# Router logits in the cross phase: computed token-along-free with the router weights stationary, then turned back to token rows

A Trainium2 kernel in raw Bass, reviewed for correctness before it was run.

## The reference

~~~python
import jax, jax.numpy as jnp
from jax import lax
import numpy as np
D_MODEL = 1024
BATCH = 1
SEQ = 512
DEPTH = 1
MEM_LEN = 256
ATT_HEADS = 16
ATT_KV_HEADS = 4
ATT_HEAD_DIM = 64
WINDOW = 128
HG_HEADS = 8
HG_DK = 128
HG_DV = D_MODEL // HG_HEADS
HG_CHUNK = 64
X_HEADS = 4
X_HEAD_DIM = D_MODEL // X_HEADS
N_GROUPS = 4
EXPERTS_PER_GROUP = 8
N_EXPERTS = N_GROUPS * EXPERTS_PER_GROUP
TOP_K = 2
EXPERT_FF = 512
EPS = 1e-6
NEG_BIG = -1e30
F_FLOOR = 1e-30
ATT_Q = ATT_HEADS * ATT_HEAD_DIM
ATT_KV = ATT_KV_HEADS * ATT_HEAD_DIM
HG_K = HG_HEADS * HG_DK
HG_V = HG_HEADS * HG_DV
IN_WIDTHS = (ATT_Q, ATT_KV, ATT_KV, HG_K, HG_K, HG_V, HG_V, D_MODEL, D_MODEL)
P_IN = ATT_Q + 2 * ATT_KV + 2 * HG_K + 2 * HG_V + 2 * D_MODEL
kernel_name = "hybrid_swa_sink_hgrn2_gated_merge_hier_moe"
def rms_norm(x, g):
    xf = x.astype(jnp.float32)
    y = xf * lax.rsqrt(jnp.mean(xf * xf, axis=-1, keepdims=True) + EPS)
    return (y * g.astype(jnp.float32)).astype(x.dtype)
def sliding_window_attention(q, k, v, sinks):
    B, S = q.shape[0], q.shape[1]
    nb = S // WINDOW
    G = ATT_HEADS // ATT_KV_HEADS
    f32 = jnp.float32
    qb = q.reshape(B, nb, WINDOW, ATT_KV_HEADS, G, ATT_HEAD_DIM).astype(f32)
    kb = k.reshape(B, nb, WINDOW, ATT_KV_HEADS, ATT_HEAD_DIM).astype(f32)
    vb = v.reshape(B, nb, WINDOW, ATT_KV_HEADS, ATT_HEAD_DIM).astype(f32)
    def with_prev(t):
        prev = jnp.pad(t[:, :-1], ((0, 0), (1, 0), (0, 0), (0, 0), (0, 0)))
        return jnp.concatenate([prev, t], axis=2)
    kk, vv = with_prev(kb), with_prev(vb)
    s = jnp.einsum('bnqhgd,bnshd->bnhgqs', qb, kk) * (ATT_HEAD_DIM ** -0.5)
    qi = jnp.arange(WINDOW)[:, None]
    kj = jnp.arange(2 * WINDOW)[None, :]
    dist = qi + WINDOW - kj
    blk = jnp.arange(nb)[:, None, None]
    valid = (dist >= 0) & (dist < WINDOW) & ((blk > 0) | (kj >= WINDOW))
    s = jnp.where(valid[None, :, None, None], s, NEG_BIG)
    sink = sinks.astype(f32).reshape(ATT_KV_HEADS, G)[None, None, :, :, None, None]
    m = jnp.maximum(jnp.max(s, axis=-1, keepdims=True), sink)
    p = jnp.where(valid[None, :, None, None], jnp.exp(s - m), 0.0)
    denom = jnp.sum(p, axis=-1, keepdims=True) + jnp.exp(sink - m)
    o = jnp.einsum('bnhgqs,bnshd->bnqhgd', p / denom, vv)
    return o.reshape(B, S, ATT_Q)
def hgrn2_chunkwise(q, k, logf, v):
    B, S = q.shape[0], q.shape[1]
    nc = S // HG_CHUNK
    def to_chunks(t):
        return t.reshape(B, nc, HG_CHUNK, HG_HEADS, t.shape[-1]).transpose(1, 0, 3, 2, 4)
    causal = jnp.tril(jnp.ones((HG_CHUNK, HG_CHUNK), dtype=bool))
    def step(state, xs):
        qc, kc, gc, vc = xs
        b = jnp.cumsum(gc, axis=2)
        o_inter = jnp.einsum('bhtk,bhkv->bhtv', qc * jnp.exp(b), state)
        diff = b[:, :, :, None, :] - b[:, :, None, :, :]
        decay = jnp.where(causal[:, :, None], jnp.exp(jnp.minimum(diff, 0.0)), 0.0)
        a = jnp.einsum('bhtk,bhtsk,bhsk->bhts', qc, decay, kc)
        o_intra = jnp.einsum('bhts,bhsv->bhtv', a, vc)
        b_last = b[:, :, -1:, :]
        new_state = (jnp.exp(b_last[:, :, 0, :])[..., None] * state
                     + jnp.einsum('bhsk,bhsv->bhkv', kc * jnp.exp(jnp.minimum(b_last - b, 0.0)), vc))
        return new_state, o_inter + o_intra
    s0 = jnp.zeros((B, HG_HEADS, HG_DK, HG_DV), jnp.float32)
    _, o = lax.scan(step, s0, (to_chunks(q), to_chunks(k), to_chunks(logf), to_chunks(v)))
    return o.transpose(1, 0, 3, 2, 4).reshape(B, S, HG_HEADS, HG_DV)
def cross_attention(h, memn, w_q, w_kv, w_o):
    B, S = h.shape[0], h.shape[1]
    q = (h @ w_q).reshape(B, S, X_HEADS, X_HEAD_DIM)
    k, v = jnp.split(memn @ w_kv, 2, axis=-1)
    k = k.reshape(B, -1, X_HEADS, X_HEAD_DIM)
    v = v.reshape(B, -1, X_HEADS, X_HEAD_DIM)
    s = jnp.einsum('bqhd,bmhd->bhqm', q, k).astype(jnp.float32) * (X_HEAD_DIM ** -0.5)
    p = jax.nn.softmax(s, axis=-1)
    o = jnp.einsum('bhqm,bmhd->bqhd', p, v.astype(jnp.float32)).reshape(B, S, D_MODEL)
    return o.astype(h.dtype) @ w_o
def hierarchical_moe(h, w_router, b_router, w_gate_up, w_down):
    B, S, D = h.shape
    t = h.reshape(B * S, D)
    logits = (t @ w_router + b_router).astype(jnp.float32)
    g_prob = jax.nn.softmax(logits[:, :N_GROUPS], axis=-1)
    e_logits = logits[:, N_GROUPS:].reshape(-1, N_GROUPS, EXPERTS_PER_GROUP)
    g_top, g_idx = lax.top_k(g_prob, 1)
    e_in = jnp.take_along_axis(e_logits, g_idx[:, :, None], axis=1)[:, 0]
    e_top, e_idx = lax.top_k(e_in, TOP_K)
    e_w = jax.nn.softmax(e_top, axis=-1) * g_top
    eid = g_idx * EXPERTS_PER_GROUP + e_idx
    combine = jnp.sum(jax.nn.one_hot(eid, N_EXPERTS, dtype=jnp.float32) * e_w[..., None], axis=1)
    out = jnp.zeros((B * S, D), jnp.float32)
    for e in range(N_EXPERTS):
        gate, up = jnp.split(t @ w_gate_up[e], 2, axis=-1)
        y = (jax.nn.silu(gate) * up) @ w_down[e]
        out = out + combine[:, e:e + 1] * y.astype(jnp.float32)
    return out.astype(h.dtype).reshape(B, S, D)
def setup_inputs(seed: int = 0) -> dict:
    key = jax.random.key(seed)
    ks = jax.random.split(key, 20)
    n = jax.random.normal
    D = D_MODEL
    return {
        "x": n(ks[0], (BATCH, SEQ, D), jnp.float32),
        "mem": n(ks[1], (BATCH, MEM_LEN, D), jnp.float32),
        "mix_norm": 1.0 + 0.05 * n(ks[2], (DEPTH, D), jnp.float32),
        "w_in": n(ks[3], (DEPTH, D, P_IN), jnp.float32) * D ** -0.5,
        "b_in": 0.02 * n(ks[4], (DEPTH, P_IN), jnp.float32),
        "attn_sinks": 0.5 * n(ks[5], (DEPTH, ATT_HEADS), jnp.float32),
        "hg_lb_logits": 0.5 * n(ks[6], (DEPTH, HG_K), jnp.float32),
        "hg_out_norm": 1.0 + 0.05 * n(ks[7], (DEPTH, HG_DV), jnp.float32),
        "w_out": n(ks[8], (DEPTH, D, D), jnp.float32) * D ** -0.5,
        "cross_norm": 1.0 + 0.05 * n(ks[9], (DEPTH, D), jnp.float32),
        "mem_norm": 1.0 + 0.05 * n(ks[10], (D,), jnp.float32),
        "w_cq": n(ks[11], (DEPTH, D, D), jnp.float32) * D ** -0.5,
        "w_ckv": n(ks[12], (DEPTH, D, 2 * D), jnp.float32) * D ** -0.5,
        "w_co": n(ks[13], (DEPTH, D, D), jnp.float32) * D ** -0.5,
        "ffn_norm": 1.0 + 0.05 * n(ks[14], (DEPTH, D), jnp.float32),
        "w_router": n(ks[15], (DEPTH, D, N_GROUPS + N_EXPERTS), jnp.float32) * D ** -0.5,
        "b_router": 0.01 * n(ks[16], (DEPTH, N_GROUPS + N_EXPERTS), jnp.float32),
        "w_gate_up": n(ks[17], (DEPTH, N_EXPERTS, D, 2 * EXPERT_FF), jnp.float32) * D ** -0.5,
        "w_down": n(ks[18], (DEPTH, N_EXPERTS, EXPERT_FF, D), jnp.float32) * EXPERT_FF ** -0.5,
        "final_norm": 1.0 + 0.05 * n(ks[19], (D,), jnp.float32),
    }
def reference(x, mem, mix_norm, w_in, b_in, attn_sinks, hg_lb_logits, hg_out_norm, w_out,
              cross_norm, mem_norm, w_cq, w_ckv, w_co, ffn_norm, w_router, b_router,
              w_gate_up, w_down, final_norm):
    B, S = x.shape[0], x.shape[1]
    f32 = jnp.float32
    offs = [sum(IN_WIDTHS[:i + 1]) for i in range(len(IN_WIDTHS) - 1)]
    lb_soft = jax.nn.softmax(hg_lb_logits.astype(f32), axis=0)
    lb_all = jnp.cumsum(lb_soft, axis=0) - lb_soft[0]
    memn = rms_norm(mem, mem_norm)
    for l in range(DEPTH):
        h = rms_norm(x, mix_norm[l])
        proj = h @ w_in[l] + b_in[l]
        q_a, k_a, v_a, q_h, f_h, i_h, og_h, g_a, g_h = jnp.split(proj, offs, axis=-1)
        att = sliding_window_attention(
            q_a.reshape(B, S, ATT_HEADS, ATT_HEAD_DIM),
            k_a.reshape(B, S, ATT_KV_HEADS, ATT_HEAD_DIM),
            v_a.reshape(B, S, ATT_KV_HEADS, ATT_HEAD_DIM),
            attn_sinks[l])
        lb = lb_all[l].reshape(HG_HEADS, HG_DK)
        fpre = f_h.astype(f32).reshape(B, S, HG_HEADS, HG_DK)
        f_gate = lb + (1.0 - lb) * jax.nn.sigmoid(fpre)
        logf = jnp.log(jnp.maximum(f_gate, F_FLOOR))
        k_h = (1.0 - lb) * jax.nn.sigmoid(-fpre)
        qh = jax.nn.silu(q_h.astype(f32)).reshape(B, S, HG_HEADS, HG_DK)
        vh = i_h.astype(f32).reshape(B, S, HG_HEADS, HG_DV)
        o_h = hgrn2_chunkwise(qh, k_h, logf, vh)
        hg = rms_norm(o_h, hg_out_norm[l]).reshape(B, S, HG_V) * jax.nn.silu(og_h.astype(f32))
        mix = (jax.nn.sigmoid(g_a.astype(f32)) * att + jax.nn.sigmoid(g_h.astype(f32)) * hg).astype(x.dtype)
        x = x + mix @ w_out[l]
        x = x + cross_attention(rms_norm(x, cross_norm[l]), memn, w_cq[l], w_ckv[l], w_co[l])
        x = x + hierarchical_moe(rms_norm(x, ffn_norm[l]), w_router[l], b_router[l], w_gate_up[l], w_down[l])
    return rms_norm(x, final_norm)
_drawn_inputs = setup_inputs
def setup_inputs(seed=0):
    import zlib
    import numpy as np
    out = dict(_drawn_inputs(seed))
    spreads = {}
    factors = {'attn_sinks': 8.0,
     'cross_norm': 3.005,
     'mem_norm': 2.872,
     'ffn_norm': 2.717,
     'b_router': 6.891}
    for name, (base, spread) in spreads.items():
        noise = np.random.default_rng([zlib.crc32(name.encode()), seed]).standard_normal(out[name].shape)
        drawn = base * np.exp(spread * noise) if base else spread * noise
        out[name] = __import__('jax').numpy.asarray(drawn.astype(out[name].dtype))
    for name, factor in factors.items():
        out[name] = (out[name] * factor).astype(out[name].dtype)
    return out
~~~

## The kernel before

This version passed the check below.

Parts that the change does not touch are left out, as marked.

~~~python
import numpy as np
import concourse.bass as bass
from concourse import mybir
from concourse.alu_op_type import AluOpType as ALU
from contextlib import ExitStack
F32 = mybir.dt.float32
BF16 = mybir.dt.bfloat16
I32 = mybir.dt.int32
U32 = mybir.dt.uint32
ACT = mybir.ActivationFunctionType
AX = mybir.AxisListType
P = 128
SEQ, D, MEM = 512, 1024, 256
NT, MT, KC = SEQ // P, MEM // P, D // P
HEADS, KVH, HD = 16, 4, 64
NJ = 8
XH, XD = 4, 256
NG, EPG, NE, FF = 4, 8, 32, 512
EPS, NEG, FLOOR, BIG = 1e-6, -1e30, 1e-30, 1e38
LN_CUT = 2.0 ** -60
ATT_SCALE, X_SCALE = HD ** -0.5, XD ** -0.5
C_QA, C_KA, C_VA, C_QH, C_FH, C_IH, C_OG, C_GA, C_GH = 0, 1024, 1280, 1536, 2560, 3584, 4608, 5632, 6656
LN_EXP_SET = "natural_log_exp_and_others"
SLOTS = 64
NB = 7
WB = 3
LEVELS = 7
FAR_ROW = 2.0 ** 20
LATE = 2
EARLY, REST = 3, 512
SPLITS = NT * D // REST
PAIRS_OF = ((0, 1), (4, 6), (3, 5))
PAIR_AT = (0, 7, 15)
ITEMS = 22
VALUE_AT = 14
HALF_K, HALF_T = KC // 2, SEQ // 2
# ... lines 37 to 58 left out
def build_kernel(nc, x, mem, mix_norm, w_in, b_in, attn_sinks, hg_lb_logits, hg_out_norm, w_out, cross_norm,
                 mem_norm, w_cq, w_ckv, w_co, ffn_norm, w_router, b_router, w_gate_up, w_down, final_norm, out):
    with ExitStack() as whole:
        def sb(name, shape, dt=F32, ctx=whole):
            return ctx.enter_context(nc.sbuf_tensor(name, shape, dt))
        psum = [whole.enter_context(nc.psum_tensor(f"bank{i}", [P, 512], F32)) for i in range(8)]
# ... lines 65 to 89 left out
        weights_landed = {n: [whole.enter_context(nc.semaphore(f"{n}_landed{i}")) for i in range(WB)]
                          for n in ("gate_up_lo", "gate_up_hi", "down")}
        ring_landed = [whole.enter_context(nc.semaphore(f"ring_landed{q}")) for q in range(4)]
        mem_home, k_home = (nc.dram_tensor(n, (P, KC, MEM), F32, kind="Internal").ap() for n in ("mem_home", "k_home"))
        x_home = nc.dram_tensor("x_home", (P, NT, D), F32, kind="Internal").ap()
        x_away = whole.enter_context(nc.semaphore("x_away"))
        y_dram = nc.dram_tensor("expert_out", ((NE - LATE) * SLOTS, D), F32, kind="Internal").ap()
        x_kept = nc.dram_tensor("x_kept", (P, KC, SEQ), F32, kind="Internal").ap()
# ... lines 98 to 110 left out
        win_landed = [front_scope.enter_context(nc.semaphore(f"win_landed{i}")) for i in range(NB)]
# ... lines 112 to 130 left out
def setup_phase(nc, psum, v):
    g = v
    with ExitStack() as ctx:
        def sb(name, shape, dt=F32):
            return ctx.enter_context(nc.sbuf_tensor(name, shape, dt))
        def sem(name):
            return ctx.enter_context(nc.semaphore(name))
# ... lines 138 to 172 left out
        BLOCKS = KC + 4
        MEM_BANKS = (4, 5, 2, 3)
        @block.sync
        def _(sp):
# ... lines 177 to 186 left out
            sp.wait_ge(x_got, KC)
            sp.dma_start(g["x_kept"], x_t[:]).then_inc(x_spilled, 16)
            sp.wait_ge(mem_got, KC)
            sp.dma_start(g["mem_home"], mem_t[:]).then_inc(x_spilled, 16)
            cols = (C_FH, C_QH, C_IH, C_QA, C_OG, C_GA, C_GH)
            for q in (0, 1, 4, 6, 2, 3, 5):
                c = cols[q]
                sp.dma_start(g["slot_at"][q], columns(g["w_in"], 0, c)).then_inc(g["win_landed"][q], 16)
            sp.wait_ge(evac, KC)
            sp.dma_start(g["k_home"], k_mem).then_inc(x_spilled, 16)
            sp.wait_ge(x_spilled, 48)
        @block.scalar
        def _(act):
# ... lines 200 to 204 left out
            act.wait_ge(const, 8)
            def root(rows, n, cols, before):
                for t in range(n):
                    if before + t:
# ... lines 209 to 212 left out
                act.wait_ge(squared, before + n)
                act.activation(ln[:, cols], ss[:, cols], ACT.Ln, bias=g["eps"][:, 0:1]).then_inc(rooted, 1)
                act.wait_ge(rooted, 1 if before == 0 else 3)
                act.activation(r[:, cols], ln[:, cols], ACT.Exp, scale=-0.5).then_inc(rooted, 1)
            act.wait_ge(mem_landed, 16)
            root(mem_rows, MT, mem_cols, 0)
# ... lines 219 to 222 left out
            for k in range(KC):
                act.wait_ge(tr_x, k + 1)
                act.activation(x_t[:, k], psum[4 + k % 2][:], ACT.Copy).then_inc(x_got, 1)
        @block.gpsimd
        def _(pool):
# ... lines 228 to 270 left out
        def _(pe):
            def weights_in(n):
                pe.wait_ge(g["ring_landed"][n % 4], 16 * (n // 4 + 1))
                if n >= 4:
                    pe.wait_ge(evac, n - 3)
            def memory_keys(n):
                weights_in(n)
# ... lines 278 to 295 left out
            pe.wait_ge(rows_landed, 16 * len(row_loads))
            pe.transpose(psum[7][:, 0:101], small_rows[:], ident[0:101, 0:101]).then_inc(cols_tr, 1)
            memory_keys(0)
            spread_rstd(MT, 1)
# ... lines 300 to 324 left out
        def _(dve):
# ... lines 326 to 358 left out
            def keys_out(n):
                dve.wait_ge(mm_done, n + 1)
                dve.tensor_tensor(k_mem[:, n, :], psum[n % 4][:, 0:MEM], mem_rstd[:], ALU.mult).then_inc(evac, 1)
            keys_out(0)
            keys_out(1)
# ... lines 364 to 371 left out
            for q in range(2):
                n = KC + q
                dve.wait_ge(mm_done, n + 1)
                for u in range(2):
                    src = slice(u * HD, (u + 1) * HD)
                    for half in range(2):
                        last = dve.tensor_scalar(g["k_dup"][half * HD:(half + 1) * HD, 2 * q + u], psum[n % 4][src, :],
                                                 b[src, C_KA // P + q:C_KA // P + q + 1], None, ALU.add)
                last.then_inc(evac, 1)
            for q in range(2):
                n = KC + 2 + q
                dve.wait_ge(mm_done, n + 1)
                c = q * P
                dve.tensor_tensor(g["v_kv"][:, :, c:c + P], psum[n % 4][:].rearrange("p (t f) -> p t f", f=P),
                                  v_bias[:, c:c + P].unsqueeze(1).broadcast_to([P, NT, P]), ALU.add).then_inc(evac, 1)
def mixer_phase(nc, psum, g):
    ident, eps = g["ident"], g["eps"]
    with ExitStack() as ctx:
        def sb(name, shape, dt=F32, c=ctx):
            return c.enter_context(nc.sbuf_tensor(name, shape, dt))
        mix = g["mix"]
        with ExitStack() as inner:
            def t2(name, shape=(P, SEQ)):
                return [sb(f"{name}{i}", list(shape), c=inner) for i in range(2)]
            def sem(name):
                return inner.enter_context(nc.semaphore(name))
# ... lines 398 to 448 left out
            tile_no = {t: i for i, t in enumerate(tiles)}
            def halves(tile, h):
                v = tile[:].rearrange("p (b i) -> p b i", i=2 * h)
                return v[:, :, 0:h], v[:, :, h:2 * h]
            PROJ, MIX, BANKS_READ, Q_READ = 9, 22, 21, 15
# ... lines 454 to 472 left out
            def _(sp):
                win = g["w_in"][0].rearrange("(k p) f -> p k f", p=P)
                FREED = {0: 7, 1: None, 4: 14, 6: None, 2: 15, 5: 22, 3: None}
# ... lines 476 to 745 left out
            def _(act):
# ... lines 747 to 851 left out
                def memory_rows(n):
                    act.wait_ge(items, ITEMS * NJ + ITEMS + n + 1)
                    act.wait_ge(proj_done, NJ)
                    for t in range(MT):
                        rows = act.activation(g["v_mem"][:, t, n * P:(n + 1) * P], psum[n % 2][:, t * P:(t + 1) * P], ACT.Copy,
                                              scale=g["mem_r"][:, t:t + 1])
                    rows.then_inc(taken, 1)
                def decay(i, m, src):
                    act.wait_ge(dif, 8 * m + i + 1)
# ... lines 861 to 1094 left out
def cross_phase(nc, psum, g):
    ident, eps, mix = g["ident"], g["eps"], g["mix"]
    R = g["routing"]
    NR = NG + NE
    with ExitStack() as ctx:
        def sb(name, shape, dt=F32):
            return ctx.enter_context(nc.sbuf_tensor(name, shape, dt))
        def sem(name):
            return ctx.enter_context(nc.semaphore(name))
        def over(tile, width):
            return tile[:].rearrange("p k f -> p (k f)").rearrange("p (k t) -> p k t", t=width)
        x_t = sb("x_t", [P, KC, SEQ])
        h_rows, k_mem, v_mem, ring, x_rows = g["h_rows"], g["k_mem"], g["v_mem"], g["ring"], g["x_rows"]
        W1, W2 = g["weights"][1], g["weights"][2]
        W0 = g["weights"][0]
        hg, q_x, o_x = over(W1[0], SEQ), over(W1[1], SEQ), over(W2[2], SEQ)
        t_sums = [over(tile, HALF_T).rearrange("p (i k) t -> p i k t", i=4) for tile in (W0[0], W0[1], W1[0])]
        spare = over(W0[2], P)
        w_sums = [[spare[:, 12 * i + HALF_K * n:12 * i + HALF_K * (n + 1)] for n in range(3)] for i in range(2)]
        sq = o_x
        sc = [over(W2[0], MEM)[:, NT * i:NT * (i + 1)] for i in range(2)]
        pt = [over(W2[0], SEQ)[:, 2 * MT + MT * i:2 * MT + MT * (i + 1)] for i in range(2)]
        ln, r = sb("ln_c", [P, SEQ]), sb("r_c", [P, SEQ])
        mx, rs, den = (sb(n, [P, XH, NT]) for n in ("mx_c", "rs_c", "den_c"))
        w_r = sb("w_r", [P, KC, NR])
        gf_row = sb("gf_row", [P, D])
        squares, squares_v = r[:, 0:P], r[:, P:2 * P]
        ss = sb("ss_c", [P, NT, KC])
        mean_s, ln_s, r_s, a_s = (sb(n, [P, NT]) for n in ("mean_s", "ln_s", "r_s", "a_s"))
        ln_x, r_x, a_x, scale_x = (sb(n, [P, NT]) for n in ("ln_x", "r_x", "a_x", "scale_x"))
        PAIRS = KC // 2
        DENSE_ITEMS = 2 + 7 * (PAIRS - 1)
        TURNED = [0, 1] + [k for p in range(1, PAIRS) for k in (2 * p + 1, 2 * p)]
        def first_item(pair):
            return DENSE_ITEMS * (pair // PAIRS) + (2 + 7 * (pair % PAIRS - 1) if pair % PAIRS else 0)
        def items_of(pair):
            return first_item(pair + 1)
        def split_no(pair):
            return pair // PAIRS * (PAIRS - 1) + pair % PAIRS - 1
        landed = g["ring_landed"]
        mm_done, evac = sem("c_block_mm"), sem("c_block_read")
        hg_set, squared, sq_summed, mean_mm, rooted = (
            sem(n) for n in ("x_scaled", "x_squared", "squares_summed", "mean_mm", "rooted_c"))
        w_r_landed, x_back, gf_landed, w_r_set = sem("w_r_landed"), sem("x_back"), sem("gf_landed"), sem("w_r_scaled")
        scores, maxed, exped, normed, turned, rows, outs, taken = (
            sem(n) for n in ("x_scores", "x_max", "x_exp", "x_probs", "x_turned", "x_rows_s", "x_out", "x_taken"))
        x_steps = sem("x_steps")
        t_summed, w_summed = sem("token_sums"), sem("weight_sums")
        logits_mm, rt, r_exp, counts, back, back_got, back_got_v = (
            sem(n) for n in ("logits", "route_steps", "route_exp", "places", "turned_back", "x_rows_taken", "h_rows_taken"))
        sq_rows, root_s, scaled = sem("rows_squared"), sem("root_s"), sem("h_rows_scaled")
        consts = sem("route_consts")
        lg = ln[:, NT * NE:NT * NE + NT * NR].rearrange("p (t f) -> p t f", f=NR)
        gp, geq = sb("gp", [P, NT, NG]), sb("geq", [P, NT, NG])
        g1, m1, m2, t1 = (sb(n, [P, NT]) for n in ("g1", "m1", "m2", "t1"))
        e_in, eq, oh1, oh2 = (sb(n, [P, NT, EPG]) for n in ("e_in", "eq", "oh1", "oh2"))
        prod = r[:, 2 * P:3 * P].rearrange("p (t g e) -> p t g e", g=NG, e=EPG)
        sel1, sel2 = R["sel1"][:], R["sel2"][:]
        both = ln[:, 0:NT * NE].rearrange("p (t e) -> p t e", e=NE)
        rev = sb("rev", [P, EPG])
        ROUTE_EXP, ROUTE_CHOSEN = (3, 21), 24
        LOGITS = (psum[2], psum[3], psum[6], psum[7])
        block = ctx.enter_context(nc.Block())
        @block.sync
        def _(sp):
            def weights(pair):
                sp.wait_ge(mm_done, items_of(pair - 2))
                for n in (2 * pair, 2 * pair + 1):
                    src = columns((g["w_out"], g["w_cq"], g["w_co"])[n // KC], n % KC)
                    sp.dma_start(ring[:, n % 4], src).then_inc(landed[n % 4], 16)
            for pair in range(2, 6):
                weights(pair)
            load_chunk(sp, g, 0, 0, "gate_up_lo")
            for pair in range(6, 8):
                weights(pair)
            load_chunk(sp, g, 1, 1, "down")
            for pair in range(8, 10):
                weights(pair)
            load_chunk(sp, g, 0, 0, "gate_up_hi")
            sp.wait_ge(scores, XH)
            load_chunk(sp, g, 1, 1, "gate_up_hi")
            for pair in range(10, 12):
                weights(pair)
            load_chunk(sp, g, 2, 2, "gate_up_lo")
            sp.wait_ge(mm_done, items_of(3 * PAIRS - 1))
            load_chunk(sp, g, 1, 1, "gate_up_lo")
            sp.wait_ge(back_got, KC)
            sp.dma_start(g["x_home"], x_rows[:]).then_inc(g["x_away"], 16)
            load_chunk(sp, g, 0, 0, "down")
            load_chunk(sp, g, 2, 2, "gate_up_hi")
            load_chunk(sp, g, 2, 2, "down")
        @block.gpsimd
        def _(pool):
            pool.iota(rev[:], [[-1, EPG]], base=EPG, channel_multiplier=0,
                      allow_small_or_imprecise_dtypes=True).then_inc(consts, 1)
            def sums_of(pair):
                a, b = ring[:, 2 * pair % 4], ring[:, (2 * pair + 1) % 4]
                n = split_no(pair)
                s_1, s_2, s_4 = w_sums[pair % 2]
                low, high = slice(0, HALF_K), slice(HALF_K, KC)
                if pair >= 2:
                    pool.wait_ge(mm_done, items_of(pair - 2))
                for block in (2 * pair, 2 * pair + 1):
                    pool.wait_ge(landed[block % 4], 16 * (3 + block // 4 + 1))
                pool.tensor_tensor(s_1, b[:, low], b[:, high], ALU.add).then_inc(w_summed, 1)
                pool.wait_ge(w_summed, 4 * n + 1)
                pool.tensor_tensor(s_2, s_1, a[:, low], ALU.subtract).then_inc(w_summed, 1)
                pool.tensor_tensor(b[:, low], a[:, low], b[:, low], ALU.subtract).then_inc(w_summed, 1)
                pool.wait_ge(w_summed, 4 * n + 2)
                pool.tensor_tensor(s_4, a[:, high], s_2, ALU.subtract).then_inc(w_summed, 1)
            def add_squares(i):
                pool.wait_ge(squared, i + 1)
                if i > 1:
                    pool.wait_ge(sq_summed, i - 1)
                pool.tensor_tensor(sq[:, 0], sq[:, 0], sq[:, TURNED[i]], ALU.add).then_inc(sq_summed, 1)
            sums_of(1)
            add_squares(1)
# ... lines 1212 to 1217 left out
            for dense in range(1, 3):
                for pair in range(PAIRS * dense + 1, PAIRS * dense + PAIRS):
                    sums_of(pair)
        @block.tensor
        def _(pe):
            def block_in(n):
                pe.wait_ge(landed[n % 4], 16 * (3 + n // 4 + 1))
            def bank_of(item):
                if item >= 2:
                    pe.wait_ge(evac, item - 1)
                return psum[item % 2]
            def whole_ks(block, act, ks, first, last, order=range(KC), ready=None):
# ... lines 1230 to 1266 left out
            def head_scores(h):
                pe.wait_ge(evac, items_of(PAIRS + h))
                if h >= 1:
                    pe.wait_ge(exped, NT * h)
# ... lines 1271 to 1276 left out
            def turn_probs(h):
                pe.wait_ge(normed, h + 1)
                for m in range(MT):
                    if h:
                        pe.wait_ge(rows, MT * h - MT + m + 1)
                    for t in range(NT):
                        mm = pe.transpose(psum[4 + m][:, t * P:(t + 1) * P], sc[h % 2][:, t, m * P:(m + 1) * P],
                                          ident[:])
                    mm.then_inc(turned, 1)
            def values(h):
                pe.wait_ge(rows, MT * (h + 1))
                for c in range(2):
                    if h:
                        pe.wait_ge(taken, 2 * h - 2 + c + 1)
                    else:
                        pe.wait_ge(rooted, 1)
                    for m in range(MT):
                        mm = pe.matmul(psum[6 + c][:], v_mem[:, m, (2 * h + c) * P:(2 * h + c + 1) * P],
                                       pt[h % 2][:, m], start=(m == 0), stop=(m == MT - 1))
                    mm.then_inc(outs, 1)
            def route_rows(i):
                n = TURNED[i]
                pe.wait_ge(evac, items_of(2 * PAIRS + n // 2) - (1 if n >= 2 and n % 2 else 0))
                if i == 0:
                    pe.wait_ge(exped, NT * XH)
                    pe.wait_ge(taken, 2 * XH)
                    pe.wait_ge(w_r_set, 1)
                    pe.wait_ge(rows, MT * XH)
                if i >= 2:
                    pe.wait_ge(back_got, i - 1)
                for t in range(NT):
                    mm = pe.transpose(psum[4 + i % 2][:, t * P:(t + 1) * P], x_t[:, n, t * P:(t + 1) * P], ident[:])
                mm.then_inc(back, 1)
                for t in range(NT):
                    mm = pe.matmul(LOGITS[t][:, 0:NR], x_t[:, n, t * P:(t + 1) * P], w_r[:, n], start=(i == 0),
                                   stop=(i == KC - 1))
                mm.then_inc(logits_mm, 1)
            whole(0, mix)
            whole(1, mix)
            for pair in range(1, PAIRS):
                products(pair, mix, 0, 7)
            whole(KC, hg, TURNED, hg_set)
            pe.wait_ge(sq_summed, KC - 1)
            for t in range(NT):
                mm = pe.matmul(psum[6][:, t:t + 1], sq[:, 0, t * P:(t + 1) * P], g["mean_d"][:, 0:1], start=True, stop=True)
            mm.then_inc(mean_mm, 1)
            whole(KC + 1, hg)
            q = PAIRS + 1
            products(q, hg, 0, 3)
            head_scores(0)
            products(q, hg, 3, 7)
            turn_probs(0)
            products(q + 1, hg, 0, 4)
            values(0)
# ... lines 1331 to 1342 left out
            first, second = 2 * KC, 2 * KC + 1
            out = 2 * PAIRS
            block_in(first)
            bank_of(first_item(out))
            pe.wait_ge(taken, 4)
            whole_ks(first, o_x, sooner, 0, KC - 1)
            pe.wait_ge(taken, 6)
            whole_ks(first, o_x, early, 0, KC - 1)
            turn_probs(3)
            block_in(second)
            bank_of(first_item(out) + 1)
            whole_ks(second, o_x, sooner, 0, KC - 1)
            values(3)
            whole_ks(second, o_x, early, 0, KC - 1)
            pe.wait_ge(taken, 8)
            whole_ks(first, o_x, late, 0, KC - 1).then_inc(mm_done, 1)
            whole_ks(second, o_x, late, 0, KC - 1).then_inc(mm_done, 1)
            for pair in range(out + 1, out + PAIRS):
                done = 2 * (pair - out - 1)
                products(pair, o_x, 0, 2)
                route_rows(done)
                products(pair, o_x, 2, 5)
                route_rows(done + 1)
                products(pair, o_x, 5, 7)
            route_rows(KC - 2)
            route_rows(KC - 1)
            def keep_warm(n):
                for _ in range(n):
                    pe.matmul(psum[1][:], ident[:], x_t[:, 0], start=True, stop=True)
            keep_warm(9)
            pe.wait_ge(rt, ROUTE_CHOSEN)
            pe.matmul(psum[0][:, 0:NE], g["tri"][:], both[:, 0], start=True, stop=True)
            pe.matmul(psum[0][:, NE:NT * NE], g["tri"][:], both[:, 1:NT], start=True, stop=False)
            for u in range(NT - 1, 0, -1):
                mm = pe.matmul(psum[0][:, u * NE:NT * NE], g["ones"][:], both[:, 0:NT - u], start=False, stop=(u == 1))
            mm.then_inc(counts, 1)
            for u in range(NT):
                mm = pe.matmul(psum[2][:, 0:NE], g["ones"][:], both[:, u], start=(u == 0), stop=(u == NT - 1))
            mm.then_inc(counts, 1)
        @block.scalar
        def _(act):
            act.preload_act_table_set(LN_EXP_SET)
            act.dma_start(x_t[:], g["x_kept"]).then_inc(x_back, 16)
            act.dma_start(w_r[:], g["w_router"][0].rearrange("(k p) f -> p k f", p=P)).then_inc(w_r_landed, 16)
            act.dma_start(gf_row[:], g["ffn_norm"][0].partition_broadcast(P)).then_inc(gf_landed, 16)
            for i, k in enumerate(TURNED):
                act.wait_ge(evac, k + 1 if k < 2 else first_item(k // 2) + (6 if k % 2 else 7))
                act.activation(hg[:, k], x_t[:, k], ACT.Copy, scale=g["g_cross"][:, k:k + 1]).then_inc(hg_set, 1)
                act.activation(sq[:, k], x_t[:, k], ACT.Square).then_inc(squared, 1)
            act.wait_ge(mean_mm, 1)
            act.activation(ln_x[:], psum[6][:, 0:NT], ACT.Ln, bias=eps[:, 0:1]).then_inc(squared, 1)
# ... lines 1394 to 1396 left out
            for h in range(XH):
# ... lines 1398 to 1404 left out
                def rows_of(h):
                    for m in range(MT):
                        act.wait_ge(turned, MT * h + m + 1)
                        if h >= 2:
                            act.wait_ge(outs, 2 * (h - 1))
                        act.activation(pt[h % 2][:, m], psum[4 + m][:], ACT.Copy).then_inc(rows, 1)
                rows_of(h)
            squared_here = 0
            for i, n in enumerate(TURNED):
                act.wait_ge(back, i + 1)
                here = x_rows[:, :, n * P:(n + 1) * P]
# ... lines 1416 to 1425 left out
            act.wait_ge(root_s, 2)
            act.activation(r_s[:], ln_s[:], ACT.Exp, scale=-0.5).then_inc(root_s, 1)
            act.wait_ge(rt, 1)
            act.wait_ge(back_got_v, KC)
            for t in range(NT):
                act.activation(h_rows[:, t], h_rows[:, t], ACT.Copy, scale=r_s[:, t:t + 1]).then_inc(scaled, 1)
            act.wait_ge(rt, ROUTE_EXP[0])
            act.activation(gp[:], gp[:], ACT.Exp).then_inc(r_exp, 1)
# ... lines 1434 to 1436 left out
        def _(dve):
            def whole_out(block, k, dst, add):
                item = first_item(block // 2) + block % 2
                dve.wait_ge(mm_done, item + 1)
                if add:
                    dve.tensor_tensor(dst[:, k], dst[:, k], psum[item % 2][:], ALU.add).then_inc(evac, 1)
                else:
                    dve.tensor_copy(dst[:, k], psum[item % 2][:]).then_inc(evac, 1)
            def products_out(pair, dst, add, first=0, last=7):
                k = 2 * pair % KC
                low, high = slice(0, HALF_T), slice(HALF_T, SEQ)
                for i in range(first, last):
                    block, half, again = ((0, low, None), (0, low, 0), (1, low, None), (1, high, None), (1, high, 3),
# ... lines 1450 to 1453 left out
                    if again is not None:
                        dve.wait_ge(evac, first_item(pair) + again + 1)
                    if add or again is not None:
                        dve.tensor_tensor(here, here, bank, ALU.add).then_inc(evac, 1)
                    else:
                        dve.tensor_copy(here, bank).then_inc(evac, 1)
            def token_sums(dense, act, ks, last=True):
                quarter = token_quarters(act)
# ... lines 1462 to 1478 left out
                dve.tensor_tensor(t_sums[dense][:, 0], quarter[0][1], quarter[0][0], ALU.subtract).then_inc(t_summed, 1)
            st = Steps(dve, x_steps)
            def maxes(h):
                dve.wait_ge(scores, h + 1)
                for b in range(2):
                    st.did(dve.tensor_reduce(mx[:, h, 2 * b:2 * b + 2],
                                             psum[2 + b][:].rearrange("p (t m) -> p t m", m=MEM), AX.X, ALU.max))
                st.sync()
                dve.scalar_tensor_tensor(mx[:, h], mx[:, h], -1.0, scale_x[:], ALU.mult, ALU.mult).then_inc(maxed, 1)
            def probs(h):
                dve.wait_ge(exped, NT * (h + 1))
                st.link(dve.reciprocal(den[:, h], rs[:, h]))
                dve.tensor_tensor(sc[h % 2], sc[h % 2], den[:, h].unsqueeze(2).broadcast_to([P, NT, MEM]),
                                  ALU.mult).then_inc(normed, 1)
            def head_out(h):
                for c in range(2):
                    dve.wait_ge(outs, 2 * h + c + 1)
                    dve.tensor_copy(o_x[:, 2 * h + c], psum[6 + c][:]).then_inc(taken, 1)
            low_sum(0, mix)
            token_sums(0, mix, slice(0, HALF_K))
            dve.wait_ge(x_back, 16)
            for n in range(2):
                whole_out(n, n, x_t, True)
            for pair in range(1, PAIRS):
                products_out(pair, x_t, True)
            dve.wait_ge(hg_set, HALF_K)
            low_sum(1, hg)
            dve.wait_ge(hg_set, KC)
            token_sums(1, hg, slice(0, HALF_K))
            dve.wait_ge(w_r_landed, 16)
            dve.tensor_tensor(w_r[:], w_r[:], g["g_ffn"].unsqueeze(2).broadcast_to([P, KC, NR]), ALU.mult).then_inc(w_r_set, 1)
            whole_out(KC, 0, q_x, False)
            dve.wait_ge(squared, KC + 2)
            newton(dve, st, r_x[:], a_x[:], psum[6][:, 0:NT], eps[:, 0:1])
            dve.tensor_scalar(scale_x[:], r_x[:], X_SCALE, None, ALU.mult).then_inc(rooted, 1)
            dve.wait_ge(rooted, 1)
            whole_out(KC + 1, 1, q_x, False)
            q = PAIRS + 1
            products_out(q, q_x, False, 0, 3)
            maxes(0)
# ... lines 1519 to 1536 left out
            dve.wait_ge(taken, 6)
            low_sum(2, o_x)
            token_sums(2, o_x, slice(0, HALF_K // 2), last=False)
            head_out(3)
            dve.wait_ge(taken, 2 * XH)
            token_sums(2, o_x, slice(HALF_K // 2, HALF_K))
            dve.wait_ge(gf_landed, 16)
            def rows_scaled(i):
                n = TURNED[i]
                dve.wait_ge(back_got, i + 1)
                c = slice(n * P, (n + 1) * P)
                dve.tensor_tensor(h_rows[:, :, c], x_rows[:, :, c],
                                  gf_row[:, c].unsqueeze(1).broadcast_to([P, NT, P]), ALU.mult).then_inc(back_got_v, 1)
            out = 2 * PAIRS
            for n in range(2):
                whole_out(2 * KC + n, n, x_t, True)
            for pair in range(out + 1, out + PAIRS):
                done = 2 * (pair - out - 1)
                products_out(pair, x_t, True, 0, 3)
                rows_scaled(done)
                products_out(pair, x_t, True, 3, 6)
                rows_scaled(done + 1)
                products_out(pair, x_t, True, 6, 7)
            for i in range(KC - 2, KC):
                n = TURNED[i]
                dve.wait_ge(back_got, i + 1)
                for t in range(2, NT):
                    here = x_rows[:, t, n * P:(n + 1) * P]
                    st.link(dve.tensor_tensor_reduce(squares_v, here, here, 1.0 / D, 0.0, ALU.mult, ALU.add,
                                                     ss[:, t, n:n + 1]))
            dve.wait_ge(sq_rows, NT * KC - 4)
            dve.tensor_reduce(mean_s[:], ss[:], AX.X, ALU.add).then_inc(root_s, 1)
            rows_scaled(KC - 2)
            rows_scaled(KC - 1)
            dve.wait_ge(root_s, 3)
            newton(dve, st, r_s[:], a_s[:], mean_s[:], eps[:, 0:1])
            k = Steps(dve, rt)
            dve.wait_ge(logits_mm, KC)
            dve.wait_ge(consts, 1)
            for t in range(NT):
                last = dve.scalar_tensor_tensor(lg[:, t], LOGITS[t][:, 0:NR], r_s[:, t:t + 1], g["router_b"][:],
                                                ALU.mult, ALU.add)
            k.link(last)
            gl = lg[:, :, 0:NG]
            def bc(t, n):
                return t[:].unsqueeze(2).broadcast_to([P, NT, n])
            k.link(dve.tensor_reduce(g1[:], gl, AX.X, ALU.max))
            k.did(dve.tensor_tensor(gp[:], gl, bc(g1, NG), ALU.subtract))
            assert k.n == ROUTE_EXP[0]
            def first_max(one, values, top, n):
                k.link(dve.tensor_tensor(one, values, bc(top, n), ALU.is_equal))
                k.link(dve.tensor_tensor(one, one, rev[:, 0:n].unsqueeze(1).broadcast_to([P, NT, n]), ALU.mult))
                k.link(dve.tensor_reduce(t1[:], one, AX.X, ALU.max))
                k.link(dve.tensor_tensor(one, one, bc(t1, n), ALU.is_equal))
            first_max(geq[:], gl, g1, NG)
            grp = geq[:].unsqueeze(3).broadcast_to([P, NT, NG, EPG])
            k.link(dve.tensor_tensor(prod, lg[:, :, NG:].rearrange("p t (g e) -> p t g e", e=EPG), grp, ALU.mult))
            k.link(dve.tensor_reduce(e_in[:], prod.rearrange("p t g e -> p t e g"), AX.X, ALU.add))
            k.link(dve.tensor_reduce(m1[:], e_in[:], AX.X, ALU.max))
# ... lines 1596 to 1625 left out
CHUNKS = {"gate_up_lo": ("w_gate_up", 0, 0), "gate_up_hi": ("w_gate_up", 1, 1), "down": ("w_down", None, 2)}
# ... lines 1627 to 1641 left out
def expert_phase(nc, psum, g):
    ident, h_rows = g["ident"], g["h_rows"]
    R = g["routing"]
    y_dram = g["y_dram"]
    y_over = nc.dram_tensor("over_out", (NE * (SEQ - SLOTS), D), F32, kind="Internal").ap()
    FC = FF // P
    with ExitStack() as ctx:
        def sb(name, shape, dt=F32, c=ctx):
            return c.enter_context(nc.sbuf_tensor(name, shape, dt))
        def sem(name, c=ctx):
            return c.enter_context(nc.semaphore(name))
# ... lines 1653 to 1730 left out
        with ExitStack() as inner:
# ... lines 1732 to 1746 left out
            G, R_, U, Y, T = psum[0], psum[1], (psum[2], psum[3]), (psum[4], psum[5]), (psum[6], psum[7])
            PAIRS = NE // 2
# ... lines 1749 to 1751 left out
            FIRST, EACH, LOOPS = 8, 6, 3
# ... lines 1753 to 1776 left out
            def tensor_main(pe):
# ... lines 1778 to 1809 left out
                def turn(e, q, w, i, j):
# ... lines 1811 to 1829 left out
                    if isinstance(e, int) and e == 2:
                        pe.wait_ge(maxrow, 1)
                        pe.transpose(T[1][0:1, 0:P], longest_f[:], ident[:]).then_inc(maxrow_got, 1)
                over_experts(pe, turn)
                longest = over["longest"](pe)
# ... lines 1835 to 1837 left out
            def scalar_main(act):
# ... lines 1839 to 1847 left out
                def rows_out(e, q, i):
                    act.wait_ge(dn_mm, e + 1)
                    if isinstance(e, int) and e >= NE - LATE:
                        act.wait_ge(stored[1], 16 * (PAIRS - 1))
                        for n in range(2):
                            rows = slice((q ^ n) * SLOTS, (q ^ n) * SLOTS + SLOTS)
                            act.activation(late_yy[n][rows, :], Y[q][rows, :], ACT.Copy).then_inc(y_got if n else late_got, 1)
                        return
                    after(act, stored[q], 16 * i)
# ... lines 1857 to 1890 left out
                for q in range(2):
                    act.wait_ge(stored[q], 16 * (PAIRS - 1))
                longest = over["longest"](act)
                hidden_rows(NE - 1, 1)
                rows_out(NE - 1, 1, PAIRS - 1)
                return longest
            TABLE = 37
# ... lines 1898 to 2030 left out
def overflow_pass(nc, psum, g, v, ctx):
    R = g["routing"]
# ... lines 2033 to 2038 left out
    FC = FF // P
    PASSES = SEQ // SLOTS - 1
# ... lines 2041 to 2043 left out
    used = ctx.enter_context(nc.semaphore("over_steps"))
    LOADS = len(range(0, NE, WB))
    G, R_, U, Y, T = psum[0], psum[1], psum[2], psum[4], psum[6]
# ... lines 2047 to 2115 left out
def finish_phase(nc, psum, g, v, ctx):
    x_rows, eps, R = g["h_rows"], g["eps"], g["routing"]
    y_dram, y_stored = v["y_dram"], v["stored"]
    def sb(name, shape, dt=F32):
        return ctx.enter_context(nc.sbuf_tensor(name, shape, dt))
    def sem(name):
        return ctx.enter_context(nc.semaphore(name))
# ... lines 2123 to 2130 left out
    EARLY_ROWS = NE - LATE
    def sum_banks(t):
        return [psum[2 * t + n] for n in range(2)]
    def gpsimd_last(pool):
        def rows_of(table, rows):
            for t in range(NT):
                for y, row in zip((y1, y2), rows):
# ... lines 2138 to 2154 left out
    def sync_last(sp):
        for t in range(NT):
            sp.wait_ge(done, t + 1)
            sp.dma_start(g["out"][0].rearrange("(n p) d -> n p d", p=P)[t], y2[:, t]).then_inc(stored, 16)
        sp.wait_ge(stored, 16 * NT)
    def tensor_last(pe):
# ... lines 2161 to 2163 left out
        def own_rows(t):
            pe.wait_ge(summed, t + 1)
            for n, bank in enumerate(sum_banks(t)):
                pe.matmul(bank[:], g["ident"][:], x_rows[:, t, n * 512:(n + 1) * 512], start=False, stop=True).then_inc(pe_summed, 1)
        pe.wait_ge(v["late_got"], 2 + LATE)
        pe.wait_ge(v["y_got"], NE)
# ... lines 2170 to 2182 left out
    def vector_last(dve):
        k = Steps(dve, v["table_steps"], 1, v["TABLE"] + 1 + NT)
        dve.wait_ge(g_landed, 16)
        for t in range(NT):
# ... lines 2187 to 2189 left out
            for n, bank in enumerate(sum_banks(t)):
                half = slice(n * 512, (n + 1) * 512)
                last = dve.scalar_tensor_tensor(y2[:, t, half], bank[:], rf[:, c], final_g[:, half], ALU.mult, ALU.mult)
            last.then_inc(done, 1)
    def scalar_last(act):
        act.wait_ge(v["dn_mm"], EARLY_ROWS)
# ... lines 2196 to 2209 left out
_INS = ["x", "mem", "mix_norm", "w_in", "b_in", "attn_sinks", "hg_lb_logits", "hg_out_norm", "w_out", "cross_norm",
        "mem_norm", "w_cq", "w_ckv", "w_co", "ffn_norm", "w_router", "b_router", "w_gate_up", "w_down", "final_norm"]
def kernel(**inputs):
# ... lines 2213 to 2216 left out
    for name in _INS:
        a = np.ascontiguousarray(inputs[name])
        arrays[f"in_{name}"] = a
        args.append(nc.dram_tensor(f"in_{name}", a.shape, mybir.dt.from_np(a.dtype), kind="ExternalInput").ap())
    out = nc.dram_tensor("out", (1, SEQ, D), F32, kind="ExternalOutput").ap()
# ... lines 2222 to 2225 left out
~~~

## The change

The router logits used to cost four narrow 36-column matmuls for each of the eight feature chunks, spread over four PSUM banks. The change makes the router weights stationary and streams all 512 tokens, one matmul per chunk. The two chunks of each pair accumulate at partitions 0 and 64 of one bank. The two halves are copied into a retired part of `o_x`, and four matmuls against a stacked identity, `halves`, add them and return token-major logits in one bank. The load that reuses `o_x` is held back until those matmuls have finished.

~~~diff
--- before.py
+++ after.py
@@ -1152,9 +1152,10 @@
         sel1, sel2 = R["sel1"][:], R["sel2"][:]
         both = ln[:, 0:NT * NE].rearrange("p (t e) -> p t e", e=NE)
         rev = sb("rev", [P, EPG])
         ROUTE_EXP, ROUTE_CHOSEN = (3, 21), 24
-        LOGITS = (psum[2], psum[3], psum[6], psum[7])
+        halves = ln[:, NT * NE + NT * NR:NT * NE + (NT + 1) * NR]
+        turned_lg = o_x[:, 0]
         block = ctx.enter_context(nc.Block())
         @block.sync
         def _(sp):
             def weights(pair):
@@ -1181,8 +1182,9 @@
             sp.wait_ge(back_got, KC)
             sp.dma_start(g["x_home"], x_rows[:]).then_inc(g["x_away"], 16)
             load_chunk(sp, g, 0, 0, "down")
             load_chunk(sp, g, 2, 2, "gate_up_hi")
+            sp.wait_ge(logits_mm, PAIRS + 1)
             load_chunk(sp, g, 2, 2, "down")
         @block.gpsimd
         def _(pool):
             pool.iota(rev[:], [[-1, EPG]], base=EPG, channel_multiplier=0,
@@ -1306,11 +1308,19 @@
                     pe.wait_ge(back_got, i - 1)
                 for t in range(NT):
                     mm = pe.transpose(psum[4 + i % 2][:, t * P:(t + 1) * P], x_t[:, n, t * P:(t + 1) * P], ident[:])
                 mm.then_inc(back, 1)
+            def logits_of(pair):
+                for u in range(2):
+                    n = TURNED[2 * pair + u]
+                    mm = pe.matmul(psum[2][64 * u:64 * u + NR, :], w_r[:, n], x_t[:, n], start=(pair == 0),
+                                   stop=(pair == PAIRS - 1))
+                mm.then_inc(logits_mm, 1)
+            def logit_rows():
+                pe.wait_ge(evac, items_of(3 * PAIRS - 1) + 2)
                 for t in range(NT):
-                    mm = pe.matmul(LOGITS[t][:, 0:NR], x_t[:, n, t * P:(t + 1) * P], w_r[:, n], start=(i == 0),
-                                   stop=(i == KC - 1))
+                    mm = pe.matmul(psum[3][:, t * NR:(t + 1) * NR], turned_lg[:, t * P:(t + 1) * P], halves,
+                                   start=True, stop=True)
                 mm.then_inc(logits_mm, 1)
             whole(0, mix)
             whole(1, mix)
             for pair in range(1, PAIRS):
@@ -1362,15 +1372,19 @@
                 products(pair, o_x, 0, 2)
                 route_rows(done)
                 products(pair, o_x, 2, 5)
                 route_rows(done + 1)
+                logits_of(done // 2)
                 products(pair, o_x, 5, 7)
             route_rows(KC - 2)
             route_rows(KC - 1)
+            logits_of(PAIRS - 1)
             def keep_warm(n):
                 for _ in range(n):
                     pe.matmul(psum[1][:], ident[:], x_t[:, 0], start=True, stop=True)
-            keep_warm(9)
+            keep_warm(2)
+            logit_rows()
+            keep_warm(7)
             pe.wait_ge(rt, ROUTE_CHOSEN)
             pe.matmul(psum[0][:, 0:NE], g["tri"][:], both[:, 0], start=True, stop=True)
             pe.matmul(psum[0][:, NE:NT * NE], g["tri"][:], both[:, 1:NT], start=True, stop=False)
             for u in range(NT - 1, 0, -1):
@@ -1493,8 +1507,9 @@
             def head_out(h):
                 for c in range(2):
                     dve.wait_ge(outs, 2 * h + c + 1)
                     dve.tensor_copy(o_x[:, 2 * h + c], psum[6 + c][:]).then_inc(taken, 1)
+            dve.tensor_tensor(halves, ident[:, 0:NR], ident[:, 64:64 + NR], ALU.add)
             low_sum(0, mix)
             token_sums(0, mix, slice(0, HALF_K))
             dve.wait_ge(x_back, 16)
             for n in range(2):
@@ -1558,8 +1573,13 @@
                 rows_scaled(done + 1)
                 products_out(pair, x_t, True, 6, 7)
             for i in range(KC - 2, KC):
                 n = TURNED[i]
+                if i == KC - 1:
+                    dve.wait_ge(logits_mm, PAIRS)
+                    for u in range(2):
+                        rows = slice(64 * u, 64 * u + NR)
+                        dve.tensor_copy(turned_lg[rows], psum[2][rows, :]).then_inc(evac, 1)
                 dve.wait_ge(back_got, i + 1)
                 for t in range(2, NT):
                     here = x_rows[:, t, n * P:(n + 1) * P]
                     st.link(dve.tensor_tensor_reduce(squares_v, here, here, 1.0 / D, 0.0, ALU.mult, ALU.add,
@@ -1570,12 +1590,12 @@
             rows_scaled(KC - 1)
             dve.wait_ge(root_s, 3)
             newton(dve, st, r_s[:], a_s[:], mean_s[:], eps[:, 0:1])
             k = Steps(dve, rt)
-            dve.wait_ge(logits_mm, KC)
+            dve.wait_ge(logits_mm, PAIRS + 1)
             dve.wait_ge(consts, 1)
             for t in range(NT):
-                last = dve.scalar_tensor_tensor(lg[:, t], LOGITS[t][:, 0:NR], r_s[:, t:t + 1], g["router_b"][:],
+                last = dve.scalar_tensor_tensor(lg[:, t], psum[3][:, t * NR:(t + 1) * NR], r_s[:, t:t + 1], g["router_b"][:],
                                                 ALU.mult, ALU.add)
             k.link(last)
             gl = lg[:, :, 0:NG]
             def bc(t, n):
~~~

## The check

The check is the build for the chip, then a run in the instruction-level simulator with its race detector on. The run must end, and the outputs must be finite and agree with the reference within bounds. The ways it can end:

A. it passes
B. a data race: two accesses to the same memory (SBUF, PSUM or DRAM) that nothing orders, a PSUM bank conflict among them
C. a semaphore race: a wait that different increments can meet, or an increment or clear that is not ordered with a wait and can change what the wait sees
D. deadlock or hang: instructions wait on each other for ever, whether the build finds the cycle, the simulator stops, or the run times out
E. NaN or inf turns up in an output or on the way
F. wrong values: finite, but they differ from the reference by more than the check allows
G. a read of memory that was never written or still holds another tile's data, or an access out of bounds
H. the build refuses the kernel: no space, an operand or instruction that the hardware rules do not allow, or a check of the builder such as low-precision accumulation
I. the chip stops the program with an error

## The review, before the run

**Layout and arithmetic.** `logits_of` writes `psum[2][64 * u:64 * u + NR, :]`, which is 36 partitions by 512 fp32, one full bank. Each of the eight entries of `TURNED` is used exactly once.

`halves` is `ident[:, 0:36] + ident[:, 64:100]`. `logit_rows` therefore gives out[token, r] = turned[r] + turned[64 + r]. Rows 36–63 and 100–127 of `turned_lg` still hold head 0's output from `head_out(0)`. They are written and finite, and they meet zero rows of `halves`.

**Two open groups in one bank.** Both u=0 and u=1 start at pair 0 and stop at pair 3, interleaved. By the Trainium skill's PSUM page, a starting matmul clears bits over the bank times the 32-partition quadrants it writes. With M=36 these are partitions 0–63 and 64–127, which do not overlap.

A 36-column output at partition 64 fits the upper 64-column tile. The expert phase already reads matmul results from both 64-row halves of a bank.

**`logits_mm`.** `logits_of` runs for `done // 2` = 0, 1, 2 and once for `PAIRS - 1`, giving 4. `logit_rows` makes it 5. The waits are `PAIRS` = 4 on vector and `PAIRS + 1` = 5 on vector and sync. Only PE increments it.

**`evac`.** `items_of(11)` = 23 × 3 = 69. The two copies raise it to 71, which is what `logit_rows` waits for. All visible increments are by vector, in order, and no later `bank_of` uses the count.

**PSUM banks.**
- `psum[2]` and `psum[3]` last held scores. `route_rows(0)` waits `exped` for all heads before the first `logits_of`, and the exponentials follow the maxes.
- Vector reads `psum[2]` after `logits_mm` ≥ 4. PE next writes that bank in the counts, after `ROUTE_CHOSEN`.
- `keep_warm` touches only `psum[1]`, already evacuated because `route_rows(7)` waits for 69.
- The four starts in `psum[3]` use disjoint columns and nothing accumulates there afterwards.

**`x_t` and `w_r`.** `logits_of(pair)` follows both `route_rows` calls for those chunks, which wait for their final `evac`. `w_r_set` is waited on at i = 0.

**`o_x[:, 0]` reuse.** The last product reads are PE instructions before `logits_of(3)`, so `logits_mm` ≥ 4 covers them. The vector engine's own token sums come earlier, and PE waits for their `t_summed` before the last of those products, so the same count covers them. The only reload is `load_chunk(sp, g, 2, 2, "down")`, now behind `sp.wait_ge(logits_mm, PAIRS + 1)`. The preceding `gate_up_hi` load goes to `W2[1]`.

**`halves` storage.** It occupies `ln[:, 272:308]`, past `both` (0–127) and `lg` (128–271). It is written by vector's first instruction with no increment. The later `evac` increments on the same in-order engine cover it, as the kernel already does with `last.then_inc`.

**Deadlock.** Vector waits for 4 before its copies. PE reaches 4 needing only `evac` 69 and `back_got` 6, both available without those copies. PE then waits for 71, which the copies supply. Sync's added wait blocks only its final load.

**Numerics.** Only the fp32 summation order changes, plus a multiplication by one. The logit change should be around 1e-6, far below plausible top-2 gaps.

**Least trust.** Vector's `rows = slice(...)` makes `rows` local to that whole function, shadowing the semaphore `rows`. Any use of that semaphore earlier in the omitted vector lines would fail at build. The visible waits on it are all on PE and its increments are on scalar, so vector has no evident need for it. The second doubt is whether the simulator's quadrant clearing for M=36 at partition 64 matches the documented rule.

Chances: A 0.85, B 0.03, C 0.01, D 0.015, E 0.005, F 0.035, G 0.01, H 0.04, I 0.005.

Forecast: A

## The result

The version passed the check. It also gave the right result on a Trainium2 chip.

## An earlier try

An earlier version of this change failed with a data race:

~~~text
PsumBankConflict: PSUM bank conflict (core 0): PE WRITE(bank3) and the earlier PE WRITE(bank3) both use PSUM bank 3, partitions 0-31, and nothing orders them: the earlier instruction is PE instruction #2570 and engine PE is only synchronized with PE instructions through #2567. PSUM collision: two Tensor Engine matmuls from different row tiles (stationary operands at SBUF partitions 0 and 64, tiling mode 64x128) write the same PSUM bank quadrant (partitions 0-127 and 0-127) without ordering. The PE array runs different row tiles of one tiling mode concurrently; on trn2 this is NRT error 1004 (PSUM_COLLISION) at 4 or more fp32 columns per matmul and silently wrong sums at 1-2 columns. Order the two with a semaphore wait, or put them on different banks. (neuron-cc's scheduler fences such pairs, in a pass concourse does not run; Tile serializes the accesses to each PSUM bank.)
Prior Instruction I-6888 :  PE Matmult wait:S[c_block_read]>=71 out=[dt.float32@bank3_set:[[512, 128], [1, 36]]] in=[dt.float32@ident_set:[[128, 36], [1, 36]], dt.float32@weights_2down_set:[[4096, 36], [1, 128]]] start_tensor_calc=True stop_tensor_calc=False tile_size=(64, 128) tile_position=(0, 0) 
[cut]
~~~

From that version to this one:

~~~diff
--- before.py
+++ after.py
@@ -1147,18 +1147,19 @@
         lg = ln[:, NT * NE:NT * NE + NT * NR].rearrange("p (t f) -> p t f", f=NR)
         gp, geq = sb("gp", [P, NT, NG]), sb("geq", [P, NT, NG])
         g1, m1, m2, t1 = (sb(n, [P, NT]) for n in ("g1", "m1", "m2", "t1"))
         e_in, eq, oh1, oh2 = (sb(n, [P, NT, EPG]) for n in ("e_in", "eq", "oh1", "oh2"))
         prod = r[:, 2 * P:3 * P].rearrange("p (t g e) -> p t g e", g=NG, e=EPG)
         sel1, sel2 = R["sel1"][:], R["sel2"][:]
         both = ln[:, 0:NT * NE].rearrange("p (t e) -> p t e", e=NE)
         rev = sb("rev", [P, EPG])
         ROUTE_EXP, ROUTE_CHOSEN = (3, 21), 24
+        halves = ln[:, NT * NE + NT * NR:NT * NE + (NT + 1) * NR]
         turned_lg = o_x[:, 0]
         block = ctx.enter_context(nc.Block())
         @block.sync
         def _(sp):
             def weights(pair):
                 sp.wait_ge(mm_done, items_of(pair - 2))
                 for n in (2 * pair, 2 * pair + 1):
                     src = columns((g["w_out"], g["w_cq"], g["w_co"])[n // KC], n % KC)
                     sp.dma_start(ring[:, n % 4], src).then_inc(landed[n % 4], 16)
@@ -1311,22 +1312,20 @@
             def logits_of(pair):
                 for u in range(2):
                     n = TURNED[2 * pair + u]
                     mm = pe.matmul(psum[2][64 * u:64 * u + NR, :], w_r[:, n], x_t[:, n], start=(pair == 0),
                                    stop=(pair == PAIRS - 1))
                 mm.then_inc(logits_mm, 1)
             def logit_rows():
                 pe.wait_ge(evac, items_of(3 * PAIRS - 1) + 2)
                 for t in range(NT):
-                    for u in range(2):
-                        rows = slice(64 * u, 64 * u + NR)
-                        mm = pe.matmul(psum[3][:, t * NR:(t + 1) * NR], turned_lg[rows, t * P:(t + 1) * P],
-                                       ident[rows, rows], start=(u == 0), stop=(u == 1))
+                    mm = pe.matmul(psum[3][:, t * NR:(t + 1) * NR], turned_lg[:, t * P:(t + 1) * P], halves,
+                                   start=True, stop=True)
                 mm.then_inc(logits_mm, 1)
             whole(0, mix)
             whole(1, mix)
             for pair in range(1, PAIRS):
                 products(pair, mix, 0, 7)
             whole(KC, hg, TURNED, hg_set)
             pe.wait_ge(sq_summed, KC - 1)
             for t in range(NT):
                 mm = pe.matmul(psum[6][:, t:t + 1], sq[:, 0, t * P:(t + 1) * P], g["mean_d"][:, 0:1], start=True, stop=True)
@@ -1503,18 +1502,19 @@
             def probs(h):
                 dve.wait_ge(exped, NT * (h + 1))
                 st.link(dve.reciprocal(den[:, h], rs[:, h]))
                 dve.tensor_tensor(sc[h % 2], sc[h % 2], den[:, h].unsqueeze(2).broadcast_to([P, NT, MEM]),
                                   ALU.mult).then_inc(normed, 1)
             def head_out(h):
                 for c in range(2):
                     dve.wait_ge(outs, 2 * h + c + 1)
                     dve.tensor_copy(o_x[:, 2 * h + c], psum[6 + c][:]).then_inc(taken, 1)
+            dve.tensor_tensor(halves, ident[:, 0:NR], ident[:, 64:64 + NR], ALU.add)
             low_sum(0, mix)
             token_sums(0, mix, slice(0, HALF_K))
             dve.wait_ge(x_back, 16)
             for n in range(2):
                 whole_out(n, n, x_t, True)
             for pair in range(1, PAIRS):
                 products_out(pair, x_t, True)
             dve.wait_ge(hg_set, HALF_K)
             low_sum(1, hg)
~~~

## Why

**Row tiles in `psum[3]`.** This place has a run behind it. The earlier try turned the logits back with two matmuls per token tile, one on `turned_lg` rows 0–35 and one on rows 64–99, into the same columns of bank 3. The detector stopped it: stationary operands "at SBUF partitions 0 and 64, tiling mode 64x128" wrote one bank quadrant "without ordering". Sharing the PE engine did not order them, because different row tiles run concurrently.

The version that passed contracts over all 128 partitions: `turned_lg[:, t * P:(t + 1) * P], halves, start=True, stop=True`. One matmul per token tile leaves no second row tile, and the sum of the two halves happens inside the contraction. `logit_rows` and the addition of `halves` are the only differences shown between the two versions.

**Idle rows of the contraction.** Rows 36–63 and 100–127 of `turned_lg` now enter the sum. `halves` is zero there, since neither `ident[:, 0:NR]` nor `ident[:, 64:64 + NR]` has a one in those rows. The operand must still be finite, because zero times NaN is NaN. `o_x[:, 0]` was written on all partitions by `head_out(0)`. Rows that nothing had written would have held NaN in the simulator (not run).

**Two open groups in `psum[2]`.** `logits_of` keeps groups at partitions 0 and 64 open across four pairs. With 36 output partitions, each start clears ⌈36/32⌉ · 32 = 64 partitions, so 0–63 and 64–127. They are also column tiles with full 128-row contraction, so they are not the row-tile pair of the earlier try.

**Copy out and turn back.** Vector waits `logits_mm` ≥ `PAIRS`, which is 4, the last of the four `logits_of` increments. Its two copies raise `evac` from 69, which is `items_of(11)` = 3 · 23, to 71. The earlier try's message prints `wait:S[c_block_read]>=71`, so the count is as reckoned. Without the `+ 2`, PE could have read `turned_lg` before the copies (not run).

The same wait covers `halves`. It is vector's first printed instruction in this phase, carries no increment, and is followed on the same engine by the `evac` increments. The detector accepted this.

**Reuse of `o_x`.** The same message names the operand `weights_2down_set`, so `turned_lg` lies in the storage that `load_chunk(sp, g, 2, 2, "down")` fills. `sp.wait_ge(logits_mm, PAIRS + 1)` holds that load until the fifth increment, after the last `logit_rows` matmul. The last printed wait before it was on `back_got`, which says nothing about these reads; the body of `load_chunk` is not printed. Without the new wait, nothing printed would order the DMA write after the PE reads (not run).

**No cycle.** In code order, PE issues `logits_of(PAIRS - 1)`, then `keep_warm(2)`, then waits for 71. Vector waits for 4 before its copies. The 4 needs no copy, so the copies run and PE proceeds.

**Numbers.** Turning back multiplies by one, and only the order of the sums changed. The check's bounds were met.

**Not settled.** No run removes a single wait, so the need for each rests on reading. Some lines around the change are not printed. No timing is shown, so the gain is unknown.

## On a chip

A simulator pass alone would leave open whether silicon keeps the two column groups in bank 2 apart as the model does; the skill's PSUM page reports that per-quadrant clearing as measured on trn2, and this version also gave the right result on a Trainium2 chip. How many chip runs there were, and on what inputs, is not shown.

## The review in hindsight

The forecast was right. Three steps carried it: the 64-partition clear regions in `psum[2]`, the count of 69 plus 2 for `evac`, and the new wait before the load that overwrites `o_x`. The worry over `rows` becoming local to the vector function was fairly left as a doubt, and the build accepted it.

There is one real gap. Of PE's own writes to bank 3 the review said only that the four starts "use disjoint columns and nothing accumulates there afterwards". That concerns the accumulate bits, not whether PE's own writes can collide. The earlier try broke on exactly that hazard, with two row tiles in one bank quadrant. The reason the present code escapes that hazard is in `turned_lg[:, t * P:(t + 1) * P]`: the stationary operand spans all 128 partitions, so there is one row tile. The review never said so.

For bank 2 it likewise argued from clearing; it remarked that the output "fits the upper 64-column tile", but did not ask whether the two groups may run at once.

## What to carry to other kernels

When small matmuls are packed into parts of the PE array, check row tiles and column tiles separately. For column tiles that share a bank, check that their outputs lie in different 32-partition quadrants, counting the rounding up of the output rows. Two row tiles of one tiling mode must not write one bank quadrant without a wait or an explicit drain, even as steps of one accumulation; a full 128-row contraction against a stacked identity avoids the pair, and then the idle rows must be checked to be finite and to meet zeros. When scratch is borrowed from a buffer with a reload pending, make the reload wait for the new last reader.
